# A change to a kernel

A Trainium2 kernel in Tile for eight cores. Each change is traced through the code before it is run; then its result is given, and at the end why.

## The inputs

From the reference program:

~~~python
D_MODEL = 2048
BATCH = 1
SEQ = 256
DEPTH = 1
CONV_CH = D_MODEL
CONV_K = 3
N_HEADS = 16
N_KV_HEADS = 4
GROUP = N_HEADS // N_KV_HEADS
HEAD_DIM = 128
CMP_LEN = 32
CMP_STRIDE = 16
CMP_HIDDEN = 2 * HEAD_DIM
SLC_LEN = 64
SLC_TOPN = 16
WINDOW = 512
Q_BLOCK = 128
D_FF = 4 * D_MODEL
PLE_DIM = 256
REL_BUCKETS = 32
REL_EXACT = REL_BUCKETS // 2
REL_MAX_DIST = 4096
LN_EPS = 1e-5
NEG_INF = -1e30
FORCE_SCORE = 1e9
DN_ALPHA = (2 * DEPTH) ** 0.25
DN_BETA = (8 * DEPTH) ** -0.25
kernel_name = "hybrid_conv_nsa_gated_block"
_drawn_inputs = setup_float32
def setup_float32(seed: int = 0) -> dict:
    key = jax.random.key(0)
    ks = jax.random.split(key, 24)
    f32 = jnp.float32
    n_in = sum(_in_sizes())
    kv_flat = CMP_LEN * HEAD_DIM
    def nrm(k, shape, scale):
        return jax.random.normal(k, shape, f32) * scale
    return {
        "x": nrm(ks[0], (BATCH, SEQ, D_MODEL), 1.0),
        "p": nrm(ks[1], (DEPTH, BATCH, SEQ, PLE_DIM), 1.0),
        "w_in": nrm(ks[2], (DEPTH, D_MODEL, n_in), D_MODEL ** -0.5),
        "conv_w": nrm(ks[3], (DEPTH, CONV_K, CONV_CH), CONV_K ** -0.5),
        "cmp_pe_k": nrm(ks[4], (DEPTH, CMP_LEN, HEAD_DIM), 0.1),
        "cmp_w1_k": nrm(ks[5], (DEPTH, kv_flat, CMP_HIDDEN), kv_flat ** -0.5),
        "cmp_w2_k": nrm(ks[6], (DEPTH, CMP_HIDDEN, HEAD_DIM), CMP_HIDDEN ** -0.5),
        "cmp_pe_v": nrm(ks[7], (DEPTH, CMP_LEN, HEAD_DIM), 0.1),
        "cmp_w1_v": nrm(ks[8], (DEPTH, kv_flat, CMP_HIDDEN), kv_flat ** -0.5),
        "cmp_w2_v": nrm(ks[9], (DEPTH, CMP_HIDDEN, HEAD_DIM), CMP_HIDDEN ** -0.5),
        "w_conv_out": nrm(ks[10], (DEPTH, CONV_CH, D_MODEL), CONV_CH ** -0.5),
        "w_attn_out": nrm(ks[11], (DEPTH, N_HEADS * HEAD_DIM, D_MODEL), (N_HEADS * HEAD_DIM) ** -0.5),
        "w_mix_out": nrm(ks[12], (DEPTH, D_MODEL, D_MODEL), DN_BETA * D_MODEL ** -0.5),
        "ln1_g": 1.0 + nrm(ks[13], (DEPTH, D_MODEL), 0.02),
        "ln1_b": nrm(ks[14], (DEPTH, D_MODEL), 0.02),
        "w_mlp_up": nrm(ks[15], (DEPTH, D_MODEL, D_FF), D_MODEL ** -0.5),
        "w_mlp_down": nrm(ks[16], (DEPTH, D_FF, D_MODEL), DN_BETA * D_FF ** -0.5),
        "w_ple": nrm(ks[17], (DEPTH, PLE_DIM, D_MODEL), DN_BETA * PLE_DIM ** -0.5),
        "w_ple_gate": nrm(ks[18], (DEPTH, D_MODEL, D_MODEL), D_MODEL ** -0.5),
        "ln2_g": 1.0 + nrm(ks[19], (DEPTH, D_MODEL), 0.02),
        "ln2_b": nrm(ks[20], (DEPTH, D_MODEL), 0.02),
        "rel_bias": nrm(ks[21], (REL_BUCKETS, N_HEADS), 0.5),
    }
def setup_float32(seed=0):
    import zlib
    import numpy as np
    out = dict(_drawn_inputs(seed))
    spreads = {}
    factors = {'cmp_pe_k': 8.0,
     'cmp_w1_k': 3.63,
     'cmp_w2_k': 3.706,
     'cmp_pe_v': 7.024,
     'ln1_g': 2.72,
     'ln1_b': 2.735,
     'ln2_g': 2.912,
     'ln2_b': 2.87,
     'rel_bias': 2.74}
    for name, (base, spread) in spreads.items():
        noise = np.random.default_rng([zlib.crc32(name.encode()), seed]).standard_normal(out[name].shape)
        drawn = base * np.exp(spread * noise) if base else spread * noise
        out[name] = __import__('jax').numpy.asarray(drawn.astype(out[name].dtype))
    for name, factor in factors.items():
        out[name] = (out[name] * factor).astype(out[name].dtype)
    return out
def setup_inputs():
    return {k: jnp.asarray(v).astype(jnp.bfloat16) for k, v in setup_float32(0).items()}
~~~

## The kernel

This version passes the check below.

~~~python
import math
from collections import deque
import numpy as np
import ml_dtypes
import concourse.bass as bass
from concourse import mybir
F32 = mybir.dt.float32
BF = mybir.dt.bfloat16
ACT = mybir.ActivationFunctionType
ALU = mybir.AluOpType
AX = mybir.AxisListType
ALPHA = 2.0 ** 0.25
EPS = 1e-5
NEG = -1e30
CORES = ("core_a", "core_b", "hbm")
C_BG, C_CG, C_HX, C_Q, C_KV, C_NG, C_MA, C_MB = 0, 2048, 4096, 6144, 8192, 11264, 11312, 13360
def input_shard_spec():
    col = (None, None, CORES)
    row = (None, CORES, None)
    return {
        "conv_w": col,
        "cmp_w1_k": row,
        "cmp_w1_v": row,
        "w_conv_out": col,
        "w_attn_out": col,
        "w_mix_out": row,
        "w_mlp_up": col,
        "w_mlp_down": row,
        "w_ple": col,
        "w_ple_gate": col,
        "rel_bias": (None, CORES),
    }
def _onehot():
    m = np.arange(512)
    dist = 255 - m
    n = np.maximum(dist, 0)
    nf = np.maximum(n, 1).astype(np.float32)
    large = 16 + (np.log(nf / np.float32(16)) / np.float32(math.log(4096 / 16)) * np.float32(16)).astype(np.int32)
    bucket = np.where(n < 16, n, np.minimum(large, 31))
    hot = np.zeros((33, 512), np.float32)
    for i in range(512):
        hot[bucket[i] if dist[i] >= 0 else 32, i] = 1.0
    return hot.astype(ml_dtypes.bfloat16)
def _consts():
    c = np.zeros((128, 386), np.float32)
    c[:, :128] = np.eye(128)
    c[:, 128] = (np.arange(128) >= 31)
    c[:, 129] = 1.0
    c[:, 130:258] = np.eye(128)[::-1]
    c[:, 258:386] = np.kron(np.eye(16), np.full((8, 8), 0.125))
    return c.astype(ml_dtypes.bfloat16)
def kernel(tc, ins, outs):
    nc = tc.nc
    out = outs[0]
    pe, dve, act, pool, sp = nc.tensor, nc.vector, nc.scalar, nc.gpsimd, nc.sync
    hot_d = nc.inline_tensor(_onehot(), name="bias_onehot")
    cst_d = nc.inline_tensor(_consts(), name="cst")
    rv_d = nc.dram_tensor("rv_scratch", [2, 512], BF, kind="Internal")
    LIMIT = 3 << 18
    with tc.sbuf_pool(name="sb", bufs=1) as sb, tc.sbuf_pool(name="wp", bufs=9) as wp, \
            tc.sbuf_pool(name="tmp", bufs=2) as tmp, \
            tc.psum_pool(name="pacc", bufs=3) as pacc, tc.psum_pool(name="ptr", bufs=2) as ptr, \
            tc.psum_pool(name="psc", bufs=3) as psc:
        def T(shape, dt=BF, name=None, tag=None):
            return sb.tile(shape, dt, tag=tag or name, name=name)
        def acc(shape, name):
            return pacc.tile(shape, F32, tag="acc", name=name)
        def scr(shape, name):
            return psc.tile(shape, F32, tag="s", name=name)
        kvg = T([128, 8, 256], name="kvg")
        cmg = T([128, 8, 120], name="cmg")
        cg = T([128, 8, 60], name="cmpg")
        ug = [sb.tile([128, 8, 2, 128], BF, tag=f"ug{h}", name=f"ug{h}") for h in range(2)]
        og = [sb.tile([128, 8, 2, 128], BF, tag=f"og{h}", name=f"og{h}") for h in range(2)]
        mg = [T([128, 8, 256], name=f"mg{h}") for h in range(2)]
        xg = [T([128, 8, 16, 16], name=f"xg{h}") for h in range(2)]
        pg = [T([128, 256], name=f"pg{t}") for t in range(2)]
        gg = T([128, 8, 12], name="gg")
        shared = [cmg, gg, kvg, cg, *ug, *og, *mg, *xg]
        pid = sp.partition_id()
        pv = dve.partition_id()
        pt = pe.partition_id()
        ph = pt // 4
        order = tc.manual_schedule(engines={mybir.EngineType.PE, mybir.EngineType.SP, mybir.EngineType.DVE, mybir.EngineType.Activation})
        order.__enter__()
        warm = T([128, 512], name="warm")
        dve.memset(warm[:], 0.0)
        mhalf = T([128, 1], F32, name="mhalf")
        dve.memset(mhalf[:], -0.5)
        res = [T([128, 256], F32, name=f"res{i}") for i in range(2)]
        zs = [T([128, 257], F32, name=f"z{i}") for i in range(2)]
        for z in zs:
            dve.memset(z[:, 256:257], math.sqrt(256.0 * EPS))
        rb = T([33, 2], name="rb")
        dve.memset(rb[32:33, :], NEG)
        cst = T([128, 386], name="cst_sb")
        act.dma_start(out=cst[:], in_=cst_d[:, :])
        ident, flip, blk = cst[:, 0:128], cst[:, 130:258], cst[:, 258:386]
        pk = T([70, 128], name="pk")
        act.dma_start(out=pk[0:6, :], in_=ins["conv_w"].rearrange("o k (i c) -> (o k i) c", c=128))
        act.dma_start(out=pk[6:38, :], in_=ins["cmp_pe_k"].rearrange("o l d -> (o l) d"))
        act.dma_start(out=pk[38:70, :], in_=ins["cmp_pe_v"].rearrange("o l d -> (o l) d"))
        hot = T([33, 512], name="hot")
        act.dma_start(out=hot[:], in_=hot_d[:, :])
        act.dma_start(out=rb[0:32, :], in_=ins["rel_bias"][:, :])
        stream = []
        hold = []
        def load(dst, src, limit=LIMIT):
            bi = sp.dma_start(out=dst, in_=src)
            flying, after = 0, []
            for b, size in reversed(stream):
                if flying >= limit and len(stream) > 7:
                    after = [b]
                    break
                flying += size
            for b in after + hold:
                tc.add_manual_dep(bi.ins, b.ins.name,
                                  mybir.DependencyInfo(mybir.DependencyClass.Sync, mybir.DependencyReason.DATA),
                                  reason="bounded weight stream")
            hold.clear()
            stream.append((bi, 2 * math.prod(dst.shape)))
        win = ins["w_in"].rearrange("o (k p) n -> p (o k) n", p=128)
        small = deque()
        def quarters(w, src, part=range(4)):
            for i in part:
                load(w[:, 4 * i:4 * i + 4, :], src[:, 4 * i:4 * i + 4, :])
                if small:
                    load(*small.popleft())
        def load_in(c0, name, w=None, part=range(4)):
            w = w or wp.tile([128, 16, 256], BF, tag="w8", name=name)
            quarters(w, win[:, :, bass.ds(c0 + pid * 256, 256)], part)
            return w
        def load_col(key, c0, name, w=None, part=range(4)):
            w = w or wp.tile([128, 16, 256], BF, tag="w8", name=name)
            quarters(w, ins[key].rearrange("o (k p) n -> p (o k) n", p=128)[:, :, c0:c0 + 256], part)
            return w
        xn = wp.tile([128, 2, 2048], BF, tag="w8", name="xn")
        xv = ins["x"].rearrange("o (t p) d -> p (o t) d", p=128)
        wcg = wp.tile([128, 16, 256], BF, tag="w8", name="wcg")
        for i in range(4):
            load(xn[:, :, i * 512:(i + 1) * 512], xv[:, :, i * 512:(i + 1) * 512])
            load(wcg[:, 4 * i:4 * i + 4, :], win[:, 4 * i:4 * i + 4, bass.ds(C_CG + pid * 256, 256)])
        wkc = wp.tile([128, 8, 256], BF, tag="w8", name="wkc")
        for i in range(2):
            load(wkc[:, 4 * i:4 * i + 4, :], win[:, bass.ds(8 * (pid // 4) + 4 * i, 4), bass.ds(C_KV + (pid % 4) * 256, 256)])
        wng = T([128, 2, 48], name="wng")
        load(wng[:], win[:, bass.ds(2 * pid, 2), C_NG:C_NG + 48])
        live = {"z": 0}
        wkv = load_in(C_KV + 1024, "wkv")
        whx = load_in(C_HX, "whx")
        def ap(t):
            return t if isinstance(t, bass.AP) else t[:]
        def exchange(dst, src, **pat):
            cc = live["cc"]
            s = cc.sems[live["n"]]
            live["n"] += 1
            inc = cc.remote_dma_broadcast_einops(ap(dst), ap(src), remote_sem=s, **pat)
            cc.wait_inc(s, inc, acquire=[ap(dst)])
        def collective(tiles):
            live["n"] = 0
            return tc.collective(replica_groups=[list(range(8))], shared_outs=[ap(t) for t in tiles], sems=len(tiles))
        queue = deque()
        def fill(us):
            while queue and us > 0:
                try:
                    us -= next(queue[0])
                except StopIteration:
                    queue.popleft()
                    us -= 0.27
        def part(gen):
            yield next(gen)
        def drain_to(gen):
            while queue and gen in queue:
                fill(0.01)
        def chain(gen):
            for us in gen:
                fill(us)
        def group(p_, w, mv, t0=None):
            for i in range(2):
                for k in range(16):
                    pe.matmul(p_[:, i, :], w[:, k, i * 128:(i + 1) * 128], mv(k), start=(k == 0), stop=(k == 15))
                    if k % 4 == 3 and (i, k) != (1, 15):
                        yield 0.27
        first = collective(shared)
        live["cc"] = first.__enter__()
        wps = pacc.tile([128, 512], F32, tag="acc", name="wps")
        for i in range(8):
            pe.matmul(wps[:], warm[:, 0:128], warm[:], start=True, stop=True)
        blkf = T([128, 128], F32, name="blkf")
        dve.tensor_scalar(blkf[:], blk, 1.0 / 256, None, ALU.mult)
        identf = T([128, 128], F32, name="identf")
        dve.tensor_copy(identf[:], ident)
        xT = sb.tile([128, 16, 256], BF, tag="xT", name="xT")
        def flip_x(k):
            tp = (psc if k % 4 else ptr).tile([128, 2, 256], BF, tag="s" if k % 4 else "tr", name="xtp")
            for j in range(2):
                for t in range(2):
                    pe.transpose(tp[:, j, t * 128:(t + 1) * 128], xn[:, t, (k + j) * 128:(k + j + 1) * 128], ident)
            if (k // 2) % 2:
                act.copy(xT[:, k:k + 2, :], tp[:])
            else:
                dve.tensor_copy(xT[:, k:k + 2, :], tp[:])
        for k in range(0, 4, 2):
            flip_x(k)
        prod = T([128, 2, 258], F32, name="prod")
        dve.memset(prod[:, :, 0:2], 0.0)
        convp = {}
        qT = T([128, 2, 256], name="qT")
        def query():
            p_ = yield from wide("qp", wq, scr)
            for i in range(2):
                act.mul(qT[:, i, :], p_[i][:], 128.0 ** -0.5)
        def xmv(t):
            return lambda k: xT[:, k, t * 128:(t + 1) * 128]
        cgs = T([128, 2, 256], F32, name="cgs")
        def conv_cg():
            p_ = [acc([128, 256], "cg") for _ in range(2)]
            for k in range(16):
                if k % 4 == 2 and k < 12:
                    flip_x(k + 2)
                    flip_x(k + 4)
                for i in range(2):
                    pe.matmul(p_[i][:], wcg[:, k, i * 128:(i + 1) * 128], xT[:, k, :], start=(k == 0), stop=(k == 15))
                if k < 15:
                    yield 0.27
            for i in range(2):
                act.copy(cgs[:, i, :], p_[i][:])
        def wide(name, w, new):
            p_ = [new([128, 256], name) for _ in range(2)]
            for k in range(16):
                for i in range(2):
                    pe.matmul(p_[i][:], w[:, k, i * 128:(i + 1) * 128], xT[:, k, :], start=(k == 0), stop=(k == 15))
                if k % 2 and k < 15:
                    yield 0.53
            return p_
        def conv_hx():
            p_ = yield from wide("hx", whx, acc)
            for i in range(2):
                dve.tensor_tensor(prod[:, i, 2:258], p_[i][:], cgs[:, i, :], ALU.mult)
            cv = T([128, 2, 256], F32, name="cv")
            for i in range(2):
                w = lambda k: pkT[:, 2 * k + i:1 + 2 * k + i]
                z = lambda k: prod[:, i, k:k + 256]
                act.activation(cv[:, i, :], z(0), ACT.Copy, scale=w(0))
                dve.scalar_tensor_tensor(cv[:, i, :], z(1), w(1), cv[:, i, :], ALU.mult, ALU.add)
                dve.scalar_tensor_tensor(cv[:, i, :], z(2), w(2), cv[:, i, :], ALU.mult, ALU.add)
            for t in range(2):
                convp["cv", t] = cv[:, :, t * 128:(t + 1) * 128]
        us = {}
        def conv_bg(t):
            p_ = acc([128, 2, 128], "bg")
            yield from group(p_, wbg, xmv(t))
            us[t] = p_
            if t:
                convolved(t)
        def convolved(t):
            u = T([128, 2, 128], name=f"u{t}")
            dve.tensor_tensor(u[:], us[t][:], convp["cv", t], ALU.mult)
            us[t] = u
        def send_u(t):
            exchange(ug[t], us[t], repeat="R p i t -> S p R i t")
        gates = {}
        def gate(nm, w, t):
            p_ = acc([128, 2, 128], "mg" + nm)
            yield from group(p_, w, xmv(t))
            g = T([128, 2, 128], F32, name=f"sig{nm}{t}")
            act.activation(g[:], p_[:], ACT.Tanh, scale=0.5)
            gates[nm, t] = g
        gt = T([128, 2, 6], F32, name="gt")
        gown = T([128, 2, 2, 3], F32, name="gown")
        def send_gates():
            gp = scr([128, 2, 48], "gp")
            for t in range(2):
                for c in range(2):
                    pe.matmul(gp[:, t, :], xflat_[:, bass.ds(pt * 512 + c * 256 + t * 128, 128)], wng[:, c, :], start=(c == 0), stop=(c == 1))
            gs = T([128, 8, 2, 6], name="gs")
            dve.tensor_copy(gs[:], gp[:].rearrange("p t (s c) -> p s t c", s=8))
            exchange(gg, gs[:].rearrange("p s t c -> p s (t c)"), rearrange="R p S f -> S p R f")
        def branch_gates():
            dve.tensor_reduce(gt[:].rearrange("p t c -> p (t c)"), gg[:].rearrange("p r f -> p f r"), AX.X, ALU.add)
            act.activation(gt[:], gt[:], ACT.Tanh, scale=0.5)
            dve.tensor_scalar(gown[:].rearrange("p t h b -> p t (h b)"), gt[:], 0.5, 0.5, ALU.mult, ALU.add)
            dve.tensor_scalar(gown[:, 0, :, 0], gown[:, 0, :, 0], cst[:, 128:129], None, ALU.mult)
        ysum = {}
        def ypart(nm, w, src, t):
            sv = src[t][:].rearrange("p r i t -> p (r i) t")
            if nm == "a":
                m = tmp.tile([128, 2, 128], F32, tag="ma", name="ma")
                y = acc([128, 2, 128], "ya")
                yield from group(y, w, lambda k: sv[:, k, :])
                dve.scalar_tensor_tensor(m[:], gates[nm, t][:], 1.0, y[:], ALU.add, ALU.mult)
                ysum[nm, t] = m
                return
            mixed[t] = [tmp.tile([128, 128], BF, tag=f"mx{i}", name="mx") for i in range(2)]
            for i in range(2):
                y = acc([128, 128], "yb")
                for k in range(16):
                    pe.matmul(y[:], w[:, k, i * 128:(i + 1) * 128], sv[:, k, :], start=(k == 0), stop=(k == 15))
                    if k % 4 == 3 and k < 15:
                        yield 0.27
                mb = tmp.tile([128, 128], F32, tag="mb", name="mb")
                dve.scalar_tensor_tensor(mb[:], gates[nm, t][:, i, :], 1.0, y[:], ALU.add, ALU.mult)
                dve.tensor_tensor(mixed[t][i][:], ysum["a", t][:, i, :], mb[:], ALU.add)
                if i == 0:
                    yield 0.27
        mixed = {}
        late = {}
        def mix(t):
            pm = tmp.tile([128, 8, 256], BF, tag="pm", name="pm")
            ps = [(scr if n < 3 else acc)([128, 512], "mxp") for n in range(4)]
            for c in range(2):
                for n in range(4):
                    pe.matmul(ps[n][:], mixed[t][c][:], wmx[:, c, n * 512:(n + 1) * 512], start=(c == 0), stop=(c == 1))
            yield 2.1
            o = pm[:].rearrange("p s f -> p (s f)")
            for n in range(4):
                if n % 2:
                    late["mix", t] = act.mul(o[:, n * 512:(n + 1) * 512], ps[n][:], 0.5)
                else:
                    dve.tensor_scalar(o[:, n * 512:(n + 1) * 512], ps[n][:], 0.5, None, ALU.mult)
            exchange(mg[t], pm, rearrange="R (S a) s f -> S (a s) R f")
        def compress():
            cpp = psc.tile([128, 4, 60], F32, tag="s", name="cpp")
            cmv = cm[:].rearrange("p r (i j) -> p r i j", i=4)
            for kv in range(2):
                for hh in range(2):
                    for i in range(4):
                        pe.matmul(cpp[:, kv * 2 + hh, :], w1[:, kv, i, :].rearrange("p (m c) -> p c m", c=2)[:, hh, :],
                                  cmv[:, kv * 4:kv * 4 + 4, i, :], start=(i == 0), stop=(i == 3))
            cpl = T([128, 4, 2, 4, 15], name="cpl")
            for i in range(2):
                late["cmp"] = dve.tensor_copy(cpl[:, :, i], cpp[:].rearrange("p q (h j) -> p h q j", h=4))
            exchange(cg, cpl[:].rearrange("p h i q j -> p (h i) (q j)"), rearrange="R p S f -> S p R f")
        def attention():
            sets = [(t, h) for t in range(2) for h in range(2)]
            sps, pps, gss, oss = {}, {}, {}, {}
            def score(j):
                t, h = sets[j]
                nk = 128 * (t + 1)
                sp_ = psc.tile([128, 2, nk], F32, tag="s", name="sp")
                bias = full[:, h, 128:256] if t == 0 else full[:, h, 0:256]
                for b in range(2):
                    pe.matmul(sp_[:, b, :], qT[:, h, t * 128:(t + 1) * 128], kk[:, b, 0:nk], start=True, stop=False)
                    pe.matmul(sp_[:, b, :], flip, bias, start=False, stop=True)
                nm = tmp.tile([128, 2], F32, tag="nm", name="nm")
                dve.tensor_reduce(nm[:], sp_[:], AX.X, ALU.max, negate=True)
                pr = tmp.tile([128, 2, nk], BF, tag="pr", name="pr")
                sm = T([128, 2], F32, name=f"sm{j}")
                for b in range(2):
                    act.activation(pr[:, b, :], sp_[:, b, :], ACT.Exp, bias=nm[:, b:b + 1], accum_out=sm[:, b:b + 1])
                sps[j], gss[j] = pr, sm
            def flip_p(j):
                t, h = sets[j]
                pp = ptr.tile([128, 2, t + 1, 128], BF, tag="tr", name="pp")
                for b in range(2):
                    for c in range(t + 1):
                        pe.transpose(pp[:, b, c, :], sps[j][:, b, c * 128:(c + 1) * 128], ident)
                pT = tmp.tile([128, 2, t + 1, 128], BF, tag="pT", name="pT")
                act.copy(pT[:], pp[:])
                pps[j] = pT
            def weigh(j):
                t, h = sets[j]
                dve.reciprocal(gss[j][:], gss[j][:])
                dve.tensor_tensor(gss[j][:], gss[j][:], gown[:, t, h, 1:3], ALU.mult)
            def values(j):
                t, h = sets[j]
                op = psc.tile([128, 2, 128], F32, tag="s", name="op")
                for b in range(2):
                    for c in range(t + 1):
                        pe.matmul(op[:, b, :], pps[j][:, b, c, :], vs[:, c, b, :], start=(c == 0), stop=(c == t))
                o1 = T([128, 128], F32, name=f"o1{j}")
                act.activation(o1[:], op[:, 0, :], ACT.Copy, scale=gss[j][:, 0:1])
                dve.scalar_tensor_tensor(o1[:], op[:, 1, :], gss[j][:, 1:2], o1[:], ALU.mult, ALU.add)
                oss[j] = o1
            o2s, ocs = {}, {}
            def compressed(t):
                ocs[t] = psc.tile([128, 2, 128], F32, tag="s", name="ocp")
                for h in range(2):
                    pe.matmul(ocs[t][:, h, :], pcT[:, 2 * t + h, :], vc[:], start=True, stop=True)
            def combine(t):
                for h in range(2):
                    j = 2 * t + h
                    o2s[j] = tmp.tile([128, 128], BF, tag=f"o2{h}", name="o2")
                    dve.scalar_tensor_tensor(o2s[j][:], ocs[t][:, h, :], gcs[:, j, :], oss[j][:], ALU.mult, ALU.add)
            def send_o(t):
                oT = T([128, 2, 128], name=f"oT{t}")
                otp = ptr.tile([128, 2, 128], BF, tag="tr", name="otp")
                for h in range(2):
                    pe.transpose(otp[:, h, :], o2s[2 * t + h][:], ident)
                act.copy(oT[:], otp[:])
                exchange(og[t], oT, repeat="R p i t -> S p R i t")
            score(0)
            score(1)
            hs = T([128, 4, 15], F32, name="hs")
            dve.tensor_reduce(hs[:], cg[:].rearrange("p r (g j) -> p g j r", g=4), AX.X, ALU.add)
            drain_to(A["bgA"])
            convolved(0)
            send_u(0)
            h2 = T([128, 4, 15], F32, name="h2")
            dve.tensor_tensor(h2[:], hs[:], hs[:], ALU.mult)
            dve.tensor_scalar(h2[:], h2[:], 0.044715, 1.0, ALU.mult, ALU.add)
            dve.tensor_tensor(h2[:], h2[:], hs[:], ALU.mult)
            act.activation(h2[:], h2[:], ACT.Tanh, scale=math.sqrt(2.0 / math.pi))
            hg = T([128, 4, 15], name="hg")
            dve.scalar_tensor_tensor(hg[:], h2[:], 1.0, hs[:], ALU.add, ALU.mult)
            yield 1.0
            flip_p(0)
            yield 0.3
            flip_p(1)
            yield 0.8
            kvcp = psc.tile([128, 143], F32, tag="s", name="kvcp")
            kcp, vcp = kvcp[:, 0:15], kvcp[0:15, 15:143]
            for hh in range(2):
                pe.matmul(kcp, w2[:, 0, hh, :], hg[:, hh, :], start=(hh == 0), stop=(hh == 1))
            for hh in range(2):
                pe.matmul(vcp, hg[:, 2 + hh, :], w2[:, 1, hh, :], start=(hh == 0), stop=(hh == 1))
            kc = T([128, 15], name="kc")
            dve.tensor_scalar(kc[:], kcp, 0.5, None, ALU.mult)
            vc = T([15, 128], name="vc")
            act.mul(vc[:], vcp, 0.5)
            weigh(0)
            values(0)
            yield 0.5
            scp = psc.tile([128, 4, 15], F32, tag="s", name="scp")
            for t in range(2):
                for h in range(2):
                    o0 = 159 if t == 0 else 31
                    pe.matmul(scp[:, 2 * t + h, :], qT[:, h, t * 128:(t + 1) * 128], kc[:], start=True, stop=False)
                    pe.matmul(scp[:, 2 * t + h, :], flip, full[:, h, o0:o0 + 225:16], start=False, stop=True)
            cmx = T([128, 4, 1], F32, name="cmx")
            dve.tensor_reduce(cmx[:], scp[:], AX.X, ALU.max)
            csb = T([128, 4, 15], F32, name="csb")
            dve.tensor_tensor(csb[:], scp[:], cmx[:].to_broadcast([128, 4, 15]), ALU.subtract)
            pc = T([128, 4, 15], name="pc")
            act.activation(pc[:], csb[:], ACT.Exp)
            csum = T([128, 4, 1], F32, name="csum")
            dve.tensor_reduce(csum[:], pc[:], AX.X, ALU.add)
            dve.reciprocal(csum[:], csum[:])
            gcs = T([128, 4, 1], F32, name="gcs")
            dve.tensor_tensor(gcs[:, :, 0], csum[:, :, 0], gown[:].rearrange("p t h b -> p (t h) b")[:, :, 0], ALU.mult)
            weigh(1)
            values(1)
            yield 0.9
            pcp = ptr.tile([15, 4, 128], BF, tag="tr", name="pcp")
            for i in range(4):
                pe.transpose(pcp[:, i, :], pc[:, i, :], ident)
            pcT = T([15, 4, 128], name="pcT")
            act.copy(pcT[:], pcp[:])
            score(2)
            yield 0.9
            compressed(0)
            combine(0)
            score(3)
            yield 0.8
            send_o(0)
            yield 0.3
            flip_p(2)
            weigh(2)
            yield 0.8
            flip_p(3)
            weigh(3)
            yield 0.2
            values(2)
            yield 0.8
            values(3)
            compressed(1)
            combine(1)
            drain_to(A["yaA"])
            yield 1.1
            send_o(1)
            run(ypart("b", wao, og, 0))
        def token_norm(g, resid, scale, gi, bi, out_bf, how="pe"):
            m = tmp.tile([128, 2], F32, tag="m", name="m")
            zz = zs[live["z"] % 2]
            live["z"] += 1
            z = zz[:, 0:256]
            sq = tmp.tile([128, 257], F32, tag="sq", name="sq")
            if how == "dve":
                p_ = tmp.tile([128, 256], F32, tag="hr", name="sum8")
                dve.tensor_reduce(p_[:], g[:].rearrange("p r f -> p f r"), AX.X, ALU.add)
                yield 2.8
            else:
                p_ = psc.tile([128, 256], F32, tag="s", name="smp")
                for r in range(8):
                    pe.matmul(p_[:], ident, g[:, r, :], start=(r == 0), stop=(r == 7))
            dve.scalar_tensor_tensor(z, resid, scale, p_[:], ALU.mult, ALU.add, accum_out=m[:, 0:1])
            act.activation(sq[:], zz[:], ACT.Square, accum_out=m[:, 1:2])
            yield 0.9
            st = ptr.tile([128, 2], F32, tag="tr", name="stp")
            pe.matmul(st[:], blkf[:], m[:], start=True, stop=True)
            va = tmp.tile([128, 1], F32, tag="va", name="va")
            mean = tmp.tile([128, 1], F32, tag="mm", name="mean")
            act.copy(mean[:], st[:, 0:1])
            dve.scalar_tensor_tensor(va[:], mean[:], mean[:], st[:, 1:2], ALU.mult, ALU.subtract, reverse1=True)
            rs = tmp.tile([128, 1], F32, tag="rs", name="rs")
            pool.tensor_tensor(rs[:], va[:], mhalf[:], ALU.pow)
            dve.scalar_tensor_tensor(z, z, mean[:], lnp[gi][:], ALU.subtract, ALU.mult)
            dve.scalar_tensor_tensor(out_bf, z, rs[:], lnp[bi][:], ALU.mult, ALU.add)
            return z, rs
        x1 = {}
        def ln1(t):
            x1[t] = T([128, 256], F32, name=f"x1f{t}")
            xb = tmp.tile([128, 256], BF, tag="xb", name="xb")
            z, rs = yield from token_norm(mg[t], xo[:, t, :], ALPHA, 0, 1, xb[:])
            yield 1.8
            tp = ptr.tile([128, 2, 128], BF, tag="tr", name="x1tp")
            for c in range(2):
                pe.transpose(tp[:, c, :], xb[:, c * 128:(c + 1) * 128], ident)
            xp = tmp.tile([128, 16, 8, 2], BF, tag="xp", name="xp")
            late["ln1", t] = act.copy(xp[:], tp[:].rearrange("p c (a s) -> p a s c", s=8))
            exchange(xg[t], xp[:].rearrange("p a s c -> p a (s c)"), repeat="R p a k -> S p R a k")
            dve.scalar_tensor_tensor(x1[t][:], z, rs[:], lnp[1][:], ALU.mult, ALU.add)
            act.mul(x1[t][:], x1[t][:], ALPHA)
        def x1T(t, k):
            return xg[t][:, :, :, k].rearrange("p r a -> p (r a)")
        hT = {}
        def up(t, i):
            if t not in hT:
                hT[t] = T([128, 8, 128], name=f"hT{t}", tag=(None, "prod")[t])
            p_ = acc([128, 2, 128], "upp")
            yield from group(p_, wup[i], lambda k: x1T(t, k))
            hr = tmp.tile([128, 2, 128], F32, tag="hr", name="hr")
            act.activation(hr[:], p_[:], ACT.Relu)
            dve.tensor_tensor(hT[t][:, 2 * i:2 * i + 2, :], hr[:], hr[:], ALU.mult)
        pT_ = T([128, 2, 256], name="plT", tag="kk")
        def ple_flip():
            tp = ptr.tile([128, 2, 256], BF, tag="tr", name="ptp")
            for k in range(2):
                for t in range(2):
                    pe.transpose(tp[:, k, t * 128:(t + 1) * 128], late["pn"][:, t, k * 128:(k + 1) * 128], ident)
            act.mul(pT_[:], tp[:], 0.5)
            yield 0.27
        tgs = {}
        def pgate(t):
            p_ = scr([128, 256], "pgp")
            for k in range(16):
                pe.matmul(p_[:], x1T(t, k), late["wgt"][:, k, :], start=(k == 0), stop=(k == 15))
                if k % 4 == 3 and k < 15:
                    yield 0.53
            tgs[t] = T([128, 256], F32, name=f"tg{t}")
            act.activation(tgs[t][:], p_[:], ACT.Tanh, scale=0.5)
        def ple_in(t):
            p_ = acc([128, 256], "plp")
            for k in range(2):
                pe.matmul(p_[:], pT_[:, k, t * 128:(t + 1) * 128], late["wpl"][:, k, :], start=(k == 0), stop=(k == 1))
            pl = tmp.tile([128, 256], BF, tag="pl", name="pl")
            dve.scalar_tensor_tensor(pl[:], tgs[t][:], 1.0, p_[:], ALU.add, ALU.mult)
            exchange(pg[t], pl, rearrange="R (S a) f -> S (a R) f")
            yield 0.27
        def residual(t):
            (dve if t else pool).tensor_tensor(res[t][:], x1[t][:], pg[t][:], ALU.add)
            return res[t]
        pds = {}
        def down(t, n):
            if t not in pds:
                pds[t] = tmp.tile([128, 8, 256], BF, tag="pm", name="pd")
            for h in range(2):
                p_ = acc([128, 256], "dnp")
                for c in range(8):
                    pe.matmul(p_[:], hT[t][:, c, :], wdn[n][:, c, h * 256:(h + 1) * 256], start=(c == 0), stop=(c == 7))
                    if c % 2 and c < 7:
                        yield 0.27
                o = pds[t][:, 2 * n + h, :]
                if h:
                    dve.tensor_copy(o, p_[:])
                else:
                    act.copy(o, p_[:])
        CUT = (0, 192, 256)
        def down_last(h):
            n_ = CUT[h + 1] - CUT[h]
            us = 0.00205 * n_
            pd = tmp.tile([128, 8, n_], BF, tag=f"pdl{h}", bufs=1, name="pdl")
            for n in range(4):
                p_ = acc([128, 2, n_], "dnp")
                for c in range(8):
                    pe.matmul(p_[:], hT[1][:, c, :], wdn[n][:, c, :].rearrange("p (s f) -> p s f", s=2)[:, :, CUT[h]:CUT[h + 1]],
                              start=(c == 0), stop=(c == 7))
                    if c % 2 and c < 7:
                        yield us
                if (h, n) == (1, 3):
                    late["down", 1] = dve.tensor_copy(pd[:, 6:8, :], p_[:])
                else:
                    act.copy(pd[:, 2 * n:2 * n + 2, :], p_[:])
                if n < 3:
                    yield us
            exchange(dl[h], pd, rearrange="R (S a) s f -> S (a s) R f")
        def send_down(t):
            pd = pds[t]
            exchange(dg[t], pd, rearrange="R (S a) s f -> S (a s) R f")
        def fin(t):
            y = T([128, 256], name=f"y{t}")
            yield from token_norm(dg[t], residual(t)[:], 1.0, 2, 3, y[:], how="dve")
            exchange(fg[0], y, repeat="R p f -> S p R f")
        def fin_last():
            y = T([128, 256], name="y1")
            z = zs[1]
            st = ptr.tile([128, 2], F32, tag="tr", name="stl")
            st2 = ptr.tile([128, 1], F32, tag="tr", name="stl")
            residual(1)
            m1, m2, ps = {}, {}, {}
            def total(h):
                ps[h] = scr([128, CUT[h + 1] - CUT[h]], "sml")
                for r in range(8):
                    pe.matmul(ps[h][:], ident, dl[h][:, r, :], start=(r == 0), stop=(r == 7))
            def moments(h):
                c = slice(CUT[h], CUT[h + 1])
                m1[h] = tmp.tile([128, 2], F32, tag="m", name="ml")
                m2[h] = tmp.tile([128, 1], F32, tag="m2", name="ml")
                sq = tmp.tile([128, 257], F32, tag="sq", name="sql")
                dve.scalar_tensor_tensor(z[:, c], ps[h][:], 1.0, res[1][:, c], ALU.mult, ALU.add, accum_out=m1[h][:, 0:1])
                act.activation(sq[:, 0:CUT[h + 1] - CUT[h] + h], z[:, CUT[h]:CUT[h + 1] + h], ACT.Square, accum_out=m2[h][:])
                dve.tensor_scalar(m1[h][:, 1:2], m1[h][:, 0:1], -1.0, None, ALU.mult)
            def average(out, m, h):
                pe.matmul(out[:], blkf[:], m[h][:], start=(h == 0), stop=(h == 1))
            yield 0.0
            total(0)
            moments(0)
            total(1)
            moments(1)
            average(st, m1, 0)
            average(st2, m2, 0)
            average(st, m1, 1)
            average(st2, m2, 1)
            va = tmp.tile([128, 1], F32, tag="va", name="va")
            dve.tensor_scalar(va[:], st[:, 0:1], st[:, 1:2], st2[:], ALU.mult, ALU.add)
            rs = tmp.tile([128, 1], F32, tag="rs", name="rs")
            pool.tensor_tensor(rs[:], va[:], mhalf[:], ALU.pow)
            dve.scalar_tensor_tensor(z[:, 0:256], z[:, 0:256], st[:, 0:1], lnp[2][:], ALU.subtract, ALU.mult)
            dve.scalar_tensor_tensor(y[:], z[:, 0:256], rs[:], lnp[3][:], ALU.mult, ALU.add)
            for h in range(4):
                exchange(fg[1][h], y[32 * h:32 * h + 32, :], repeat="R p f -> S p R f")
        def store(eng, src, t, row=0, rows=128):
            o = out[0, t * 128 + row // 8:t * 128 + row // 8 + 1, 0:1]
            return eng.dma_start(out=bass.AP(o.tensor, o.offset, [[256, rows], [16 * 2048, 8], [1, 256]]), in_=src)
        def run(*gens):
            for g in gens:
                for _ in g:
                    pass
        A = {}
        run(conv_cg())
        pkp = ptr.tile([128, 70], BF, tag="tr", name="pkp")
        pe.transpose(pkp[:], pk[:], cst[0:70, 0:70])
        pkT = T([128, 70], F32, name="pkT")
        dve.tensor_copy(pkT[:], pkp[:])
        rvp = psc.tile([2, 512], F32, tag="s", name="rvp")
        pe.matmul(rvp[:], rb[:], hot[:], start=True, stop=True)
        rvs = T([2, 512], name="rvs")
        dve.tensor_copy(rvs[:], rvp[:])
        load(rv_d[:, :], rvs[:])
        wq = load_in(C_Q, "wq")
        wbg = load_in(C_BG, "wbg")
        w1 = T([128, 2, 4, 256], name="w1")
        for i, key in enumerate(("cmp_w1_k", "cmp_w1_v")):
            load(w1[:, i], ins[key].rearrange("o (l d) n -> d (o l) n", d=128))
        full = T([128, 2, 384], name="full")
        toeplitz = []
        for h in range(2):
            base = rv_d[h:h + 1, 0:1]
            toeplitz.append((full[:, h, :], bass.AP(base.tensor, base.offset, [[1, 128], [1, 384]])))
        load(*toeplitz[0])
        wma = load_in(C_MA, "wma", part=(0,))
        load(*toeplitz[1])
        load_in(C_MA, "wma", wma, (1,))
        w2 = T([128, 2, 2, 128], name="w2")
        for i, key in enumerate(("cmp_w2_k", "cmp_w2_v")):
            load(w2[:, i], ins[key].rearrange("o (p c) n -> p (o c) n", c=2))
        load_in(C_MA, "wma", wma, (2,))
        lnp = [T([128, 256], name=f"lnp{i}") for i in range(4)]
        def load_ln(*which):
            for i in which:
                v = ins[("ln1_g", "ln1_b", "ln2_g", "ln2_b")[i]][0:1, 0:1]
                load(lnp[i][:], bass.AP(v.tensor, v.offset, [[0, 16], [256, 8], [1, 256]]))
        wup, wdn = [], []
        def load_ple():
            late["pn"] = T([128, 2, 256], name="pn")
            load(late["pn"][:], ins["p"].rearrange("a b (t p) d -> p (a b t) d", p=128))
            late["wpl"] = T([128, 2, 256], name="wpl")
            load(late["wpl"][:], ins["w_ple"].rearrange("o (k p) n -> p (o k) n", p=128))
        def load_up(i, part=range(4)):
            w = load_col("w_mlp_up", 256 * i, f"wup{i}", wup[i] if i < len(wup) else None, part)
            if i == len(wup):
                wup.append(w)
        def load_gate(part):
            late["wgt"] = load_col("w_ple_gate", 0, "wgt", late.get("wgt"), part)
        def load_down(*which):
            for i in which:
                w = wp.tile([128, 8, 512], BF, tag="w8", name=f"wdn{i}")
                for c in range(4):
                    load(w[:, 2 * c:2 * c + 2, :], ins["w_mlp_down"].rearrange("o (c p) n -> p (o c) n", p=128)[:, 2 * c:2 * c + 2, 512 * i:512 * i + 512])
                wdn.append(w)
        def enqueue(**gens):
            A.update(gens)
            queue.extend(gens.values())
        enqueue(bgA=conv_bg(0), bgB=conv_bg(1))
        kcp_ = [acc([128, 256], "kvc") for _ in range(2)]
        xflat_ = xT[:].rearrange("p k t -> p (k t)")
        for i in range(2):
            for k in range(8):
                pe.matmul(kcp_[i][:], wkc[:, k, i * 128:(i + 1) * 128], xflat_[:, bass.ds(ph * 2048 + k * 256, 256)],
                          start=(k == 0), stop=(k == 7))
        cms = T([128, 8, 2, 4, 15], name="cms")
        pos = pkT[:, bass.ds(6 + 32 * ((pv % 4) // 2), 32)].rearrange("p (s i) -> p s i", i=4)
        for i in range(2):
            a0 = kcp_[i][:, 0:1]
            win_ap = bass.AP(a0.tensor, a0.offset, [list(a0.ap[0]), [4, 8], [1, 4], [16, 15]])
            dve.scalar_tensor_tensor(cms[:, :, i], pos.unsqueeze(3).to_broadcast([128, 8, 4, 15]), 0.5, win_ap, ALU.mult, ALU.add)
        exchange(cmg, cms[:].rearrange("p s h i j -> p s (h i j)"), rearrange="R p S f -> S p R f")
        send_gates()
        kvT = T([128, 2, 2, 2, 256], name="kvT")
        def keyvalue():
            p_ = yield from wide("kvp", wkv, scr)
            for i in range(2):
                twice = p_[i][:].unsqueeze(1).to_broadcast([128, 2, 256])
                dve.tensor_copy(kvT[:, 0, i], twice)
                act.copy(kvT[:, 1, i], twice)
        run(keyvalue())
        exchange(kvg, kvT[:].rearrange("p g i j t -> p (g i j) t"), rearrange="R p S t -> S p R t")
        run(conv_hx(), query())
        cm = T([128, 8, 60], name="cm")
        cmh = cmg[:].rearrange("p r (h f) -> p (r h) f", h=2)
        dve.tensor_tensor(cm[:], cmh[:, 0:8], cmh[:, 8:16], ALU.add)
        seg = kvg[:].rearrange("p (s v o) t -> p s v o t", s=2, v=2)
        kk = T([128, 2, 256], name="kk")
        dve.tensor_copy(kk[:].unsqueeze(2), seg[:, :, 0, bass.ds(pv // 4, 1), :])
        vT = T([128, 2, 256], name="vT")
        dve.tensor_copy(vT[:].unsqueeze(2), seg[:, :, 1, bass.ds(pv // 4, 1), :])
        vp = ptr.tile([128, 2, 2, 128], BF, tag="tr", name="vp")
        for t in range(2):
            for b in range(2):
                pe.transpose(vp[:, t, b, :], vT[:, b, t * 128:(t + 1) * 128], ident)
        vs = T([128, 2, 2, 128], name="vs")
        act.copy(vs[:], vp[:])
        fill(1.0)
        compress()
        branch_gates()
        hold.append(late["cmp"])
        xo = T([128, 2, 256], name="xo")
        xflat = ins["x"].rearrange("o t (s f) -> (o t s) f", s=8)
        for t in range(2):
            small.append((xo[:, t, :], xflat[bass.ds(t * 1024 + pid * 128, 128), :]))
        load_in(C_MA, "wma", wma, (3,))
        wmb = load_in(C_MB, "wmb")
        wco = load_col("w_conv_out", 0, "wco")
        wao = load_col("w_attn_out", 0, "wao")
        wmx = wp.tile([128, 2, 2048], BF, tag="w8", name="wmx")
        for c in range(2):
            for i in range(2):
                load(wmx[:, c, 1024 * i:1024 * i + 1024], ins["w_mix_out"].rearrange("o (c p) n -> p (o c) n", p=128)[:, c, 1024 * i:1024 * i + 1024], 2 * LIMIT)
        load_ln(0, 1)
        enqueue(maA=gate("a", wma, 0), mbA=gate("b", wmb, 0), yaA=ypart("a", wco, ug, 0),
                maB=gate("a", wma, 1), mbB=gate("b", wmb, 1), yaB=ypart("a", wco, ug, 1))
        fill(1.5)
        chain(attention())
        send_u(1)
        run(mix(0))
        hold.append(late["mix", 0])
        load_up(0)
        load_up(1, (0, 1, 2))
        wu = ins["w_mlp_up"].rearrange("o (k p) n -> p (o k) n", p=128)
        load(wup[1][:, 12:14, :], wu[:, 12:14, 256:512])
        queue.append(ypart("b", wao, og, 1))
        fill(3.4)
        chain(ln1(0))
        hold.append(late["ln1", 0])
        load(wup[1][:, 14:16, :], wu[:, 14:16, 256:512])
        load_up(2, (0, 1))
        fill(1000)
        run(mix(1))
        hold.append(late["mix", 1])
        load_up(2, (2, 3))
        load_up(3)
        load_gate((0, 1))
        queue.extend([up(0, i) for i in range(4)])
        fill(3.6)
        chain(ln1(1))
        hold.append(late["ln1", 1])
        load_gate((2, 3))
        load_down(0, 1, 2, 3)
        load_ple()
        load_ln(2, 3)
        fill(1000)
        gate0 = pgate(0)
        for _ in range(2):
            next(gate0)
        first.__exit__(None, None, None)
        dg = {0: sb.tile([128, 8, 256], BF, tag="ug0", name="dg0")}
        d1 = sb.tile([128, 2048], BF, tag="ug1", name="dg1")
        dl = [d1[:, 8 * CUT[h]:8 * CUT[h + 1]].rearrange("p (r f) -> p r f", r=8) for h in range(2)]
        fg = {t: sb.tile([128, 8, 256], BF, tag=f"og{t}", name=f"fg{t}") for t in range(2)}
        fg[1] = [fg[1][32 * h:32 * h + 32] for h in range(4)]
        with collective([*pg, dg[0], *dl, fg[0], *fg[1]]) as live["cc"]:
            run(up(1, 0), gate0, *[up(1, i) for i in range(1, 4)])
            run(*[down(0, n) for n in range(4)])
            send_down(0)
            last = fin_last()
            last_ple = ple_in(1)
            gate1 = pgate(1)
            queue.extend([ple_flip(), part(gate1), part(gate1), ple_in(0), gate1, last_ple, down_last(0), down_last(1)])
            drain_to(gate1)
            chain(fin(0))
            fill(2.0)
            next(last)
            fill(1000)
            early = store(sp, fg[0][:], 0)
            tc.add_manual_dep(early.ins, late["down", 1].ins.name,
                              mybir.DependencyInfo(mybir.DependencyClass.Sync, mybir.DependencyReason.DATA),
                              reason="the last exchange goes first")
            run(last)
            for h in range(4):
                store(act if h % 2 else sp, fg[1][h], 1, 32 * h, 32)
        order.__exit__(None, None, None)
~~~

## The check

Each version is built for the chip and then run in the instruction-level simulator with its race detector on. The run must end, and the outputs must be finite and agree with the reference within bounds. A version can fail by a data race, a semaphore race, a deadlock, NaN or inf, wrong values, a read of memory that it has not written, or a refusal by the build. The simulator fills memory that was never written with NaN and refuses most reads of bytes that still belong to an earlier tile. Tile gives a tile its slot at its first write; tiles of one tag take their slots in the order in which the code first writes them, while other ready work may be reordered; a deadlock over slots is found when the kernel is built.

## Change 1, to the kernel above

~~~diff
--- before.py
+++ after.py
@@ -595,34 +595,31 @@
             y = T([128, 256], name="y1")
             z = zs[1]
             st = ptr.tile([128, 2], F32, tag="tr", name="stl")
-            st2 = ptr.tile([128, 1], F32, tag="tr", name="stl")
             residual(1)
-            m1, m2, ps = {}, {}, {}
+            ml, ps = {}, {}
             def total(h):
                 ps[h] = scr([128, CUT[h + 1] - CUT[h]], "sml")
                 for r in range(8):
                     pe.matmul(ps[h][:], ident, dl[h][:, r, :], start=(r == 0), stop=(r == 7))
             def moments(h):
                 c = slice(CUT[h], CUT[h + 1])
-                m1[h] = tmp.tile([128, 2], F32, tag="m", name="ml")
-                m2[h] = tmp.tile([128, 1], F32, tag="m2", name="ml")
+                n_ = CUT[h + 1] - CUT[h]
+                ml[h] = tmp.tile([128, 2], F32, tag="m", name="ml")
                 sq = tmp.tile([128, 257], F32, tag="sq", name="sql")
-                dve.scalar_tensor_tensor(z[:, c], ps[h][:], 1.0, res[1][:, c], ALU.mult, ALU.add, accum_out=m1[h][:, 0:1])
-                act.activation(sq[:, 0:CUT[h + 1] - CUT[h] + h], z[:, CUT[h]:CUT[h + 1] + h], ACT.Square, accum_out=m2[h][:])
-                dve.tensor_scalar(m1[h][:, 1:2], m1[h][:, 0:1], -1.0, None, ALU.mult)
-            def average(out, m, h):
-                pe.matmul(out[:], blkf[:], m[h][:], start=(h == 0), stop=(h == 1))
+                dve.scalar_tensor_tensor(z[:, c], ps[h][:], 1.0, res[1][:, c], ALU.mult, ALU.add, accum_out=ml[h][:, 0:1])
+                e = z[:, CUT[h]:CUT[h + 1] + h]
+                dve.scalar_tensor_tensor(sq[:, 0:n_ + h], e, 1.0, e, ALU.mult, ALU.mult, accum_out=ml[h][:, 1:2])
+            def average(h):
+                pe.matmul(st[:], blkf[:], ml[h][:], start=(h == 0), stop=(h == 1))
             yield 0.0
             total(0)
             moments(0)
             total(1)
             moments(1)
-            average(st, m1, 0)
-            average(st2, m2, 0)
-            average(st, m1, 1)
-            average(st2, m2, 1)
+            average(0)
+            average(1)
             va = tmp.tile([128, 1], F32, tag="va", name="va")
-            dve.tensor_scalar(va[:], st[:, 0:1], st[:, 1:2], st2[:], ALU.mult, ALU.add)
+            dve.scalar_tensor_tensor(va[:], st[:, 0:1], st[:, 0:1], st[:, 1:2], ALU.mult, ALU.subtract, reverse1=True)
             rs = tmp.tile([128, 1], F32, tag="rs", name="rs")
             pool.tensor_tensor(rs[:], va[:], mhalf[:], ALU.pow)
             dve.scalar_tensor_tensor(z[:, 0:256], z[:, 0:256], st[:, 0:1], lnp[2][:], ALU.subtract, ALU.mult)
~~~

### Trace

1. Hunks in order, all inside `fin_last`.
- `st2` (psum pool `ptr`, tag `"tr"`, [128,1]) is removed; `st` [128,2] stays.
- `m1, m2` become `ml`. Tag `"m"` [128,2] keeps two allocations, and tag `"m2"` disappears.
- In `moments`, the `act.activation(... ACT.Square ...)` and the `-1.0` `tensor_scalar` go. A VectorE `scalar_tensor_tensor` squares `e` into `sq` and accumulates into `ml[h][:, 1:2]`.
- `average(out, m, h)` becomes `average(h)`, one matmul of N=2 into `st`. Four matmuls become two.
- `va` becomes a `scalar_tensor_tensor` with `st[:, 0:1]` as in0 and as scalar, and `st[:, 1:2]` as in1, with `reverse1=True`.

2. Names and slots. `ml` is read only by `moments` and `average`, and `n_` is set before its use. No remaining line in the function uses `st2`, `m1` or `m2`. Tag `"tr"` has `bufs=2`; before, `st` and `st2` took both slots, now one is taken. Tag `"m"` has two slots, and `ml[0]` and `ml[1]` are written in turn. The slot for `ml[0]` waits on an older `m` from `token_norm`, whose last reader is `pe.matmul(st[:], blkf[:], m[:], ...)`. In `fin(0)` that matmul is issued inside `chain(fin(0))`, before `next(last)`, and nothing in it waits on `fin_last`. Demand falls, so no slot cycle is added.

3. Ranges for h=0. `CUT = (0, 192, 256)`, so `n_` = 192 and `c` = 0:192. `e` = `z[:, 0:192]` and `sq[:, 0:192]`: the lengths match. For h=1: `n_` = 64, `c` = 192:256, `e` = `z[:, 192:257]` with 65 elements, and `sq[:, 0:65]`. Is column 256 of `z` written? `dve.memset(z[:, 256:257], math.sqrt(256.0 * EPS))` writes it for each entry of `zs`, and `z = zs[1]` is the full [128,257] tile. Its square is 256·EPS, and `blkf` divides by 256 after its 0.125 spread over eight rows. `blk` is 0.125 in 8×8 blocks, so eight rows each carrying 256·EPS give 0.125·8·256·EPS/256 = EPS. Epsilon enters once, as before.

4. Order of `z` writes and the square. The first `scalar_tensor_tensor` writes `z[:, c]`, and the next VectorE instruction reads it as both in0 and in1. The Trainium skill's VectorE page says program order alone does not make a same-engine read-after-write safe and that a semaphore does. Both accesses are through the tiles, so Tile tracks the RAW edge and emits the wait. The two accumulator outputs land in different columns of `ml[h]`, and the matmul reading `ml[h][:]` depends on both. Every byte of `ml[h]` is therefore written before it is read.

5. Operand legality of the square. in0 and in1 are both SBUF and start at partition 0, so they share a quadrant and the hang condition for differing quadrants does not arise. The fp32 output goes to SBUF. Does `accum_out` sum when op1 is `mult`? The other uses with this instruction have op1 `ALU.add`, so the printed code does not decide whether the accumulation is fixed to add. If it followed op1, column 1 would be a product and the variance would be wrong. This stays an open possibility.

6. The matmul accumulation. `average(0)` has start=True and clears the bits of the bank that holds `st`, then writes columns 0 and 1. `average(1)` has start=False and adds on both columns. No other group shares that bank, since a live tile has its own PSUM bank. Column 0 gives the mean and column 1 gives E[z²]+EPS. Merging the two groups is sound: each element still gets the sum of the h=0 and h=1 parts. The fp32 operands match those that the old calls passed.

7. Arithmetic of `va`. op0: mean·mean. op1 with reversed operands: in1 − mean² = E[z²] + EPS − mean². The same form stands in `token_norm`: `dve.scalar_tensor_tensor(va[:], mean[:], mean[:], st[:, 1:2], ALU.mult, ALU.subtract, reverse1=True)`. As algebra this is right, and it equals the old mean·(−mean)+E2.

8. Operand placement of `va`. Here in0 is `st[:, 0:1]`, and `st` comes from `ptr`, a psum pool. The scalar is also `st[:, 0:1]` in PSUM, and in1 is `st[:, 1:2]` in PSUM. Is that allowed? The Trainium skill's PSUM page states that a VectorE instruction may take at most one tensor input from PSUM, that the second of two is read as zeros with no error from the chip, and that pointer scalars do not count. The scalar therefore does not count, but in0 and in1 are both tensor inputs, so the limit is exceeded by one.

9. Does any line put one of them in SBUF? In `token_norm` the line `act.copy(mean[:], st[:, 0:1])` moves the mean to an SBUF tile first, leaving only `st[:, 1:2]` as a PSUM tensor input. In the removed form, `st[:, 0:1]` was the only tensor input, with `st[:, 1:2]` and `st2[:]` as pointer scalars. That is what the negated column provided. The new line has neither arrangement, so the suspicion stands.

10. How the breach would show. A rule on operands of this kind can be tested when the instruction is built, because the memory space of each operand is known from its tile; that would be a refusal. If the build lets it through and the chip's behaviour is modelled, in1 reads as zero and `va` = 0 − mean², which is negative wherever the mean is not zero. `pool.tensor_tensor(rs[:], va[:], mhalf[:], ALU.pow)` would raise that to −0.5 and give NaN in `rs`, then in `y`. The printed lines do not show which check is first, but the build precedes any run.

11. Remaining places. The later `dve.scalar_tensor_tensor(z[:, 0:256], z[:, 0:256], st[:, 0:1], lnp[2][:], ...)` has `st` only as a pointer scalar, with SBUF tensors: legal and unchanged. The first instruction in `moments` has one PSUM tensor input, `ps[h][:]`, with `res[1][:, c]` in SBUF: legal. The removed ScalarE Square leaves no orphaned wait, since Tile generates them. The exchanges over `fg[1]` are untouched.

12. Weighing. Ranges, slots, epsilon and accumulation close. The reduction of `accum_out` with op1 `mult` is undecided and would matter only in the run. The two PSUM tensor inputs of the `va` instruction break a stated VectorE limit on every schedule, and the operand check at build is the earliest place to meet it. The forecast is a refusal by the build, with NaN through `ALU.pow` of a negative variance as the next likely form.

Verdict before the run: the build refuses it (chance of passing: 14 in 100).

### Result

The version was refused by the build.

~~~text
ValueError: I-1820: both tensor inputs of this Vector instruction are in PSUM, and the engine takes the second as zeros. Copy one of them to SBUF first
I-1820 was traced at kernel.py:731
~~~

## Trying a fix

Steps 8 and 9 found this fault. I-1820, traced at kernel.py:731, names the `va` instruction: in0 `st[:, 0:1]` and in1 `st[:, 1:2]` both lie in PSUM. A repair must put one in SBUF; copying the mean, as `token_norm` does, keeps the merged averages.

~~~diff
--- before.py
+++ after.py
@@ -620,5 +620,7 @@
             average(1)
             va = tmp.tile([128, 1], F32, tag="va", name="va")
-            dve.scalar_tensor_tensor(va[:], st[:, 0:1], st[:, 0:1], st[:, 1:2], ALU.mult, ALU.subtract, reverse1=True)
+            mean = tmp.tile([128, 1], F32, tag="mm", name="mean")
+            act.copy(mean[:], st[:, 0:1])
+            dve.scalar_tensor_tensor(va[:], mean[:], mean[:], st[:, 1:2], ALU.mult, ALU.subtract, reverse1=True)
             rs = tmp.tile([128, 1], F32, tag="rs", name="rs")
             pool.tensor_tensor(rs[:], va[:], mhalf[:], ALU.pow)
~~~

The `va` instruction now has one PSUM tensor input, `st[:, 1:2]`, and an SBUF mean, the same form that `token_norm` already runs. Tag `"mm"` exists with two slots and its older tiles are read to the end in `fin(0)`, so neither space nor slot order changes. The remaining risk is the one of step 5: whether `accum_out` adds when op1 is `ALU.mult`. If it multiplies, the variance and the outputs are wrong; this doubt is the larger part of the risk. Chance of passing: 70 in 100.

The patched version passed the check.

The pass confirms that `va` with one PSUM tensor input builds and agrees with the reference; the patched version was not run on a chip. The patch cures the fault. It keeps the two merged averages and the square on VectorE, and only `va` gives up reading the mean straight from `st`: `act.copy` puts one ScalarE instruction back between the averages and `va`. A copy to SBUF was not the only repair, as the sentence with "must" above has it: the removed `tensor_scalar` form, with a negated mean as a pointer scalar, also leaves one PSUM tensor input.

## Why change 1 failed

The rule is the one on the Trainium skill's PSUM page: a VectorE instruction takes at most one tensor input from PSUM, and pointer scalars do not count. Before the change `dve.tensor_scalar(va[:], st[:, 0:1], st[:, 1:2], st2[:], ALU.mult, ALU.add)` kept it, with one tensor input and two pointer scalars.

On a chip. The build refuses this version, so no program exists and nothing reaches a chip.

The trace in hindsight. Steps 8 and 9 decided it: the operand count, then the absence of any copy to SBUF.

The refusal does not settle the doubt of step 5 about the accumulator. The patched version does: it keeps `ALU.mult, ALU.mult, accum_out=ml[h][:, 1:2]` and agrees with the reference, so in the simulator that form sums.

Step 10 left open which check comes first; the result settles it as the build. Its NaN alternative was not run.

To carry over. When several PSUM columns feed one Vector instruction, count its tensor inputs separately from its pointer scalars. Replacing `tensor_scalar` by `scalar_tensor_tensor` can turn a scalar operand into a second tensor input.
